# A change to a kernel

A Trainium2 kernel in raw Bass. Each change is traced through the code before it is run; then its result is given, and at the end why.

## The inputs

From the reference program:

~~~python
D_MODEL = 2048
BATCH = 1
SEQ = 256
DEPTH = 2
DEC_BATCH = 8
DEC_SEQ = 8
PAST_LEN = 2048
PAGE_SIZE = 128
N_MIXERS = 2
N_RET_LAYERS = (DEPTH + 1) // 2
N_CONV_LAYERS = DEPTH // 2
N_META = 16
RET_HEADS = 8
RET_DK = D_MODEL // RET_HEADS
RET_DV = 2 * RET_DK
RET_QK = RET_HEADS * RET_DK
RET_V = RET_HEADS * RET_DV
CHUNK = 128
CONV_WIDTH = 3
CONV_E = D_MODEL
ROPE_BASE = 10000.0
LN_EPS = 1e-5
GN_EPS = 1e-6
DEEPNORM_ALPHA = (2.0 * DEPTH) ** 0.25
DEEPNORM_BETA = (8.0 * DEPTH) ** -0.25
kernel_name = "retnet_shortconv_hybrid_step"
_drawn_inputs = setup_inputs
def setup_inputs(seed: int = 0) -> dict:
    key = jax.random.key(seed)
    ks = jax.random.split(key, 13)
    f32 = jnp.float32
    x_prompt = jax.random.normal(ks[0], (BATCH, SEQ, D_MODEL), f32)
    x_sample = jax.random.normal(ks[1], (DEC_BATCH, DEC_SEQ, D_MODEL), f32)
    gam = 1.0 - np.exp2(-5.0 - np.arange(RET_HEADS, dtype=np.float32))
    s_scale = jnp.asarray((1.0 / (1.0 - gam)) ** 0.5, f32)[None, None, :, None, None]
    state_ret = jax.random.normal(ks[2], (N_RET_LAYERS, DEC_BATCH, RET_HEADS, RET_DK, RET_DV), f32) * s_scale
    state_conv = jax.random.normal(ks[3], (N_CONV_LAYERS, DEC_BATCH, CONV_WIDTH - 1, CONV_E), f32)
    meta = jax.random.normal(ks[4], (N_META, D_MODEL), f32)
    w_ret_in = jax.random.normal(ks[5], (N_RET_LAYERS, D_MODEL, 2 * RET_QK + 2 * RET_V), f32) * D_MODEL ** -0.5
    w_ret_out = (jax.random.normal(ks[6], (N_RET_LAYERS, RET_V, D_MODEL), f32)
                 * (2.0 / (RET_V + D_MODEL)) ** 0.5 * DEEPNORM_BETA)
    w_conv_in = jax.random.normal(ks[7], (N_CONV_LAYERS, D_MODEL, 4 * CONV_E), f32) * D_MODEL ** -0.5
    conv_w = jax.random.normal(ks[8], (N_CONV_LAYERS, CONV_WIDTH, CONV_E), f32) * CONV_WIDTH ** -0.5
    w_conv_out = (jax.random.normal(ks[9], (N_CONV_LAYERS, CONV_E, D_MODEL), f32)
                  * (2.0 / (CONV_E + D_MODEL)) ** 0.5 * DEEPNORM_BETA)
    ln_g = 1.0 + 0.02 * jax.random.normal(ks[10], (DEPTH, D_MODEL), f32)
    ln_b = 0.02 * jax.random.normal(ks[11], (DEPTH, D_MODEL), f32)
    return {"x_prompt": x_prompt, "x_sample": x_sample, "state_ret": state_ret, "state_conv": state_conv,
            "meta": meta, "w_ret_in": w_ret_in, "w_ret_out": w_ret_out, "w_conv_in": w_conv_in,
            "conv_w": conv_w, "w_conv_out": w_conv_out, "ln_g": ln_g, "ln_b": ln_b}
def setup_inputs(seed=0):
    import zlib
    import numpy as np
    out = dict(_drawn_inputs(seed))
    spreads = {}
    factors = {}
    for name, (base, spread) in spreads.items():
        noise = np.random.default_rng([zlib.crc32(name.encode()), seed]).standard_normal(out[name].shape)
        drawn = base * np.exp(spread * noise) if base else spread * noise
        out[name] = __import__('jax').numpy.asarray(drawn.astype(out[name].dtype))
    for name, factor in factors.items():
        out[name] = (out[name] * factor).astype(out[name].dtype)
    return out
~~~

## The kernel

This version passes the check below. Parts that the changes do not touch are left out, as marked.

~~~python
import math
from contextlib import ExitStack
import numpy as np
import concourse.bass as bass
from concourse import mybir
F32 = mybir.dt.float32
F32R = mybir.dt.float32r
ALU = mybir.AluOpType
ACT = mybir.ActivationFunctionType
P = 128
D = 2048
KT = D // P
SEQ, META, NB, DSEQ, PAST = 256, 16, 8, 8, 2048
NSAMP = NB * DSEQ
PROMPT = META + SEQ
T = PROMPT + NSAMP
WIDTH = 3
CUT = META - (WIDTH - 1)
N = T - CUT
NOUT = N - (WIDTH - 1)
NP_ = PROMPT - CUT
HEADS, DK, DV = 8, 256, 512
DKB, DVB = DK // P, DV // P
ALPHA = float(np.float32(4.0 ** 0.25))
LN_EPS, GN_EPS = 1e-5, 1e-6
KEY = [(0, 128), (128, 128), (256, 80)]
QRY = [(0, 128 - CUT), (128 - CUT, 128), (256 - CUT, 80)]
SC = [(0, NP_), (128 - CUT, NP_ - (128 - CUT)), (256 - CUT, 80)]
A_AT = [0, NP_ + NSAMP, NP_ + NSAMP + SC[1][1] + NSAMP]
A_LEN = A_AT[2] + 80
M_AT = [0, SC[0][1], SC[0][1] + SC[1][1]]
QD_AT = M_AT[2] + SC[2][1]
KD_AT = QD_AT + NSAMP
TAB = KD_AT + T
HALF = 1024
CPH = 32
RAW = 4
SPL = 2
NE = KT
CPE = 8
HEAD_CH = HEADS * CPH
CONV_CH = NE * CPE
OUT_CH = KT * 2
ROWS_U = 10
FIRST, SUMS, SQS, TURN, LESS = 4, KT - 2, (KT - 2, KT - 2), 3, 13
SLOTS = 8
CENTRE_AT = {30: (0,), 31: (1,)}
CENTRE_CONV = {1: (2, 3, 4), 2: (5, 6, 7, 8), 3: (9, 10, 11, 12), 4: (13, 14, 15)}
CONV_W = WIDTH + 2
QS_AT = {5: (0,), 6: (1,), 7: (2,), 10: (3, 4), 11: (5,), 12: (6, 7), 13: (8,), 14: (9, 10), 15: (11,),
         16: (12, 13), 17: (14,), 18: (15,)}
KV_AT = {25: 0, 29: 1, 33: 2, 37: 3}
KU_AT = {26 + t: t for t in range(16)}
EARLY = (4, 9)
XC = 8
KV_NEXT = 2
KV_CONV = {(2, 0): 0, (2, 5): 1, (3, 2): 2, (3, 7): 3}
KU_CONV = {(2, 1): 0, (2, 2): 1, (2, 3): 2, (2, 4): 3, (2, 6): 4, (2, 7): 5, (3, 0): 6, (3, 1): 7,
           (3, 3): 8, (3, 4): 9, (3, 5): 10, (3, 6): 11, (4, 0): 12, (4, 1): 13, (4, 2): 14, (4, 3): 15}
PLAIN = 5
KS_AT = {17: (0, 1, 2), 18: (3, 4, 5), 19: (6, 7), 20: (8, 9), 21: (10, 11)}
VS_AT = {22: (8, 9, 10, 11), 23: (0, 1, 2), 24: (3, 4, 5), 25: (6, 7)}
C_HI = (1, 1, 0, 0), (1, 0, 1, 0)
SA_AT = {5: 0, 7: 1, 12: 2, 14: 3, 16: 4, 17: 5, 18: 6, 20: 7}
def due(table, i, first=False, last=False):
    own = [(0, table[i])] if i in table and not last else []
    return own + ([(1, table[i + CPH])] if i + CPH in table and not first else [])
class Count:
    def __init__(self, sem, per=1, credit=0):
        self.sem, self.per, self.credit = sem, per, credit
    def at(self, r, j=1, back=0):
        return r * self.per + (j + self.credit - back * self.per)
def hybrid_step(nc, x_t, w_head, w_conv, w_cout, s_in, tables, trig, consts, lnp, cw, cs_in,
                y_t, s_prompt, s_out, cs_out):
    ctx = ExitStack()
    with ctx:
        def sb(name, shape, dt=F32):
            return ctx.enter_context(nc.sbuf_tensor(name, [P] + shape, dt))
        def count(name, per=1, credit=0):
            return Count(ctx.enter_context(nc.semaphore(name)), per, credit)
# ... lines 81 to 86 left out
        lnt = sb("ln_params", [2, 2, KT])
        bank_p = [ctx.enter_context(nc.psum_tensor(f"proj{i}", [P, 512], F32)) for i in range(2)]
        bank_q = ctx.enter_context(nc.psum_tensor("qs", [P, 512], F32))
        bank_r = [ctx.enter_context(nc.psum_tensor(f"side{i}", [P, 512], F32)) for i in range(5)]
# ... lines 91 to 97 left out
        def rb(name, shape, dt=F32):
            return ret.enter_context(nc.sbuf_tensor(name, [P] + shape, dt))
# ... lines 100 to 131 left out
        ln_s4, ln_su, ln_qs, ln_c = (sb(n, [N]) for n in ("ln_first_sum_or_mean", "ln_sum", "ln_square_sum", "ln_first_mean"))
        ln_m = ln_s4
        ln_v, ln_x = sb("ln_var", [3, N]), sb("ln_centred", [SLOTS, N])
# ... lines 135 to 139 left out
        ln_r = ln_v[:, 2]
# ... lines 141 to 183 left out
        def norms(name, per=1, credit=0):
            return [count(f"ln{i}_{name}", per, credit) for i in range(2)]
# ... lines 186 to 188 left out
        n_mean, n_m, n_f, n_sd = norms("mean_done"), norms("mean_read"), norms("var_steps"), norms("std_made")
        n_t, n_t2, n_s, n_h, n_o, n_l = (norms(n) for n in ("less_mean", "less_mean_dve", "scaled", "hi", "y", "lo"))
# ... lines 191 to 199 left out
        def sums_read(n, k):
            return (p_dve.sem, p_dve.at(HEADS - 1, 5 + k)) if n == 0 else (o_read.sem, k + 1)
        def square_used(n, k):
            return (n_qs[n].sem, n_qs[n].at(0, k + 1)) if k < SQS[n] else (n_qp[n].sem, k + 1 - SQS[n])
        def blk(k, n=0):
            c = slice(META if n else CUT, T)
            return acc[:, k, c] if isinstance(k, int) else acc[:, bass.ds(k, 1), c].rearrange("p a n -> p (a n)")
        def cols(ap, n):
            return ap[:, 2 * n:N]
        def conv_done(j, i):
            return j * CPE + (HEAD_CH + SPL + i + 1)
        def out_done(j, i):
            return j * 4 + (HEAD_CH + CONV_CH + SPL + i + 1)
        block = ctx.enter_context(nc.Block())
        def w(src, slot):
            return src[:, slot, :].rearrange("p (k n) -> p k n", k=8)
        @block.sync
        def _(sp):
            def load_chunk(base, r, per, i, src):
                sp.wait_ge(w_l.sem, r * per + (base + i + 1))
                sp.dma_start(w_raw[:, i % RAW, :], src).then_inc(w_in[i % RAW].sem, 16)
# ... lines 221 to 229 left out
            def stack_rows(n, hi, lo, of, st, ps, st_in, ps_in):
                c, f = (n // 2, n % 2) if n < 8 else (n - 8, 0)
                rows = hi if C_HI[of][c] else lo
                if n < 8:
                    t0 = META + f * (NSAMP // 2)
                    sp.dma_start(st[c:P:4, f, :].bitcast(F32), rows[t0:t0 + NSAMP // 2, 2, :].bitcast(F32)).then_inc(st_in.sem, 16)
                else:
                    sp.dma_start(ps[META * c:META * c + META, :].bitcast(F32), rows[0:META, 2, :].bitcast(F32)).then_inc(ps_in.sem, 16)
# ... lines 238 to 271 left out
        def _(pool):
# ... lines 273 to 285 left out
            def store(h, b, back=0):
                pool.wait_ge(s_new.sem, s_new.at(h, 8 * (b // 4) + 4 + b % 4 + 1, back))
                pool.sem_inc(passed.sem, 1)
                pool.dma_start(s_out[b, h - back], sb_[:, b % 4, :, :]).then_inc(sb_out[b % 4].sem, 16)
            def reload(h, b, back=0):
                pool.wait_ge(sb_out[b % 4].sem, sb_out[b % 4].at(h, 16 * (b // 4 + 1), back))
                pool.sem_inc(passed.sem, 1)
                nxt = s_in[b + 4, h - back] if b < NB - 4 else s_in[b + 4 - NB, h + 1 - back]
                pool.dma_start(sb_[:, b % 4, :, :], nxt).then_inc(sb_in[b % 4].sem, 16)
            def norm_zero(n):
                sem, v = sums_read(n, 0)
                pool.wait_ge(sem, v)
                pool.memset(ln_s4[:, :], 0.0)
                pool.memset(ln_qs[:, :], 0.0).then_inc(n_zero[n].sem, 1)
                pool.wait_ge(n_zero[n].sem, 1)
                pool.sem_inc(n_qs[n].sem, n_qs[n].credit)
            def add_sum(n, k):
                sem, v = sums_read(n, k)
                pool.wait_ge(sem, v)
                if k:
                    pool.wait_ge(n_su[n].sem, k)
                src, dst = cols(ln_s4 if k <= FIRST else ln_su, n), cols(ln_s4 if k < FIRST else ln_su, n)
                pool.tensor_tensor(dst, src, blk(k, n), ALU.add).then_inc(n_su[n].sem, 1)
            def add_square(n, slot, made, before):
                pool.wait_ge(n_sq[n].sem, made)
                pool.wait_ge(n_qs[n].sem, before)
                s = cols(ln_qs, n)
                pool.tensor_tensor(s, s, cols(ln_x[:, slot], n), ALU.add).then_inc(n_qs[n].sem, 1)
            def less_mean():
                pool.wait_ge(n_m[1].sem, 1)
                for k in range(LESS):
                    pool.tensor_tensor(blk(k, 1), blk(k, 1), cols(ln_m, 1), ALU.subtract).then_inc(n_t[1].sem, 1)
# ... lines 318 to 333 left out
            def head(h, first, last):
                if not first:
                    rest_of_states(h, False)
                pool.wait_ge(y_ve.sem, y_ve.at(h))
                pool.tensor_tensor(rstd[:, :], gvar[:, :], mhalf[:, :], ALU.pow).then_inc(y_rs.sem, 1)
                if not last:
                    pool.wait_ge(a_f.sem, a_f.at(h, 3))
                    pool.sem_inc(passed.sem, 1)
                    pool.dma_start(tab[:, :], tables[h + 1, :, 0:TAB]).then_inc(tab_in.sem, 16)
                pool.wait_ge(st_read.sem, st_read.at(h, 2))
                pool.sem_inc(passed.sem, 1)
                pool.dma_start(s_prompt[h], pst[:, :, :]).then_inc(st_out.sem, 16)
                if last:
                    norm_zero(0)
                    for k in range(SUMS):
                        add_sum(0, k)
                    for q in range(SQS[0]):
                        add_square(0, q % SLOTS, q + 1, n_qs[0].at(0, q))
                else:
                    for b in range(KV_NEXT):
                        store(h, b)
                    reload(h, 0)
                    pool.wait_ge(st_out.sem, h * 16 + 16)
                    pool.sem_inc(st_free.sem, 1)
# ... lines 358 to 367 left out
            with pool.Fori(3, OUT_CH // 4 - 1) as j:
                for i in range(TURN):
                    add_square(1, i, n_sq[1].at(j, i - 5, 1), n_qs[1].at(j, i - 6, 1))
                for e in range(2):
                    pool.wait_ge(o_read.sem, o_read.at(j, e + 1))
                    pool.wait_ge(n_su[1].sem, 2 * j + e)
                    s = cols(ln_su, 1)
                    pool.tensor_tensor(s, s, blk(2 * j + e, 1), ALU.add).then_inc(n_su[1].sem, 1)
            for q in range(12, SQS[1]):
                add_square(1, q % TURN, q + 1, n_qs[1].at(0, q))
# ... lines 378 to 385 left out
        def _(act):
            def round_chunk(base, r, per, i):
                rounds = per // RAW
                first = base // RAW
                act.wait_ge(w_in[i % RAW].sem, r * (16 * rounds) + 16 * (first + i // RAW + 1))
                act.wait_ge(w_hu.sem, r * per + (base + i + 1))
                act.wait_ge(w_l.sem, r * per + (base + i + 1 - SPL + RAW))
                act.copy(w_hi[:, i % SPL, :], w_raw[:, i % RAW, :]).then_inc(w_h.sem, 1)
            act.sem_inc(st_read.sem, st_read.credit)
            act.wait_ge(touch_set.sem, 1)
            for c in range(XC):
                cs = slice(c * KT // XC, (c + 1) * KT // XC)
                act.wait_ge(x_in[c].sem, 16)
                act.copy(xh[:, cs, 0:T], acc[:, cs, :]).then_inc(x_h.sem, 1)
                if c in (1, 5):
                    round_chunk(0, 0, CPH, c // 4)
            act.wait_ge(zero_set.sem, 1)
            def first_mean():
                act.wait_ge(n_first[1].sem, 1)
                act.activation(cols(ln_c, 1), bank_q[:, 2:N], ACT.Copy, scale=float(KT // FIRST)).then_inc(n_c[1].sem, 1)
            def gained_hi(c):
                for k in (2 * c, 2 * c + 1):
                    act.wait_ge(*sums_read(0, k))
                    act.activation(xh[:, k, CUT:T], blk(k), ACT.Identity, scale=lnt[:, 0, 0, k:k + 1]).then_inc(n_h[0].sem, 1)
            def square(n, slot, made):
                act.wait_ge(n_x[n].sem, made)
                x = cols(ln_x[:, slot], n)
                act.activation(x, x, ACT.Square).then_inc(n_sq[n].sem, 1)
            def head(h, first, last=False):
                act.activation(gate_touch[:, :], gate_touch[:, :], ACT.Silu).then_inc(gate_set.sem, 1)
                def s_round(t):
                    b = t // 2
                    if t % 2 == 0:
                        act.wait_ge(sa_in[b % 2].sem, h * 64 + 16 * (b // 2 + 1))
                    act.wait_ge(s_q.sem, s_q.at(h, t - 1))
                    act.copy(s_hi[:, t % 2, :], sa[:, b % 2, t % 2, :]).then_inc(s_h.sem, 1)
                def z_round(*js):
                    for j in js:
                        act.wait_ge(z_f.sem, z_f.at(h, j + 1))
                        act.copy(z_hi[:, j, :], tmp[:, j % 2, 0:N]).then_inc(z_h.sem, 1)
                def side(i):
                    if first and i == 2:
                        act.wait_ge(con_in.sem, 16)
                        act.copy(fold[:, :], fold_raw).then_inc(fold_set.sem, 1)
                    if i == 4:
                        act.wait_ge(q_rot.sem, q_rot.at(h, 2))
                        act.copy(q_hi, q_raw).then_inc(q_h.sem, 1)
                        act.wait_ge(qs_t.sem, qs_t.at(h))
                        act.copy(qz_rows[:, :, :, 0:8],
                                 tmp[:, 0, 0:DKB * NSAMP].rearrange("p (d b r) -> p d b r", d=DKB, b=NB)
                                 ).then_inc(qz_h.sem, 1)
                    if i == 8:
                        act.wait_ge(k_rot.sem, k_rot.at(h, 2))
                        act.copy(kt_hi, k_raw).then_inc(k_h.sem, 1)
                    if 10 <= i <= 16 and i % 2 == 0:
                        g = 4 + (i - 10) // 2
                        act.wait_ge(w_lu.sem, w_lu.at(h, 2 * g + 2))
                        act.copy(v_t[:, g - 4, :], bank_p[g % 2][:, 0:T]).then_inc(p_act.sem, 1)
                    if i == 12:
                        for m in range(3):
                            rows = KEY[m][1]
                            src = (bank_r[3][0:rows, 256 * m:256 * m + 256] if m < 2 else bank_r[4][0:rows, 0:256])
                            act.wait_ge(kt_done.sem, kt_done.at(h, m + 1))
                            act.copy(k_hi[0:rows, m, :], src).then_inc(kn_h.sem, 1)
                    if i in (13, 14):
                        for m in ((0, 1), (2,))[i - 13]:
# ... lines 452 to 454 left out
                            rows = KEY[m][1]
                            act.copy(a_hi[0:rows, A_AT[m]:A_AT[m] + n], at[0:rows]).then_inc(a_h.sem, 1)
                    if i == 17:
                        for m in range(3):
                            rows = KEY[m][1]
                            act.wait_ge(vt_done.sem, vt_done.at(h, m + 1))
                            act.copy(v_hi[0:rows, m, :], bank_r[m][0:rows, :]).then_inc(vn_h.sem, 1)
                    if 18 <= i <= 24 and i % 2 == 0:
                        g = 8 + (i - 18) // 2
                        act.wait_ge(w_lu.sem, w_lu.at(h, 2 * g + 2))
                        act.activation(gate[:, g - 8, :], bank_p[g % 2][:, 0:N], ACT.Silu).then_inc(p_act.sem, 1)
                    if i == 19:
                        act.wait_ge(s_q.sem, s_q.at(h, 2 * NB))
                        act.copy(y_f[:, 0, :], bank_q[:, :]).then_inc(yf_h.sem, 1)
                    if i == 24:
                        z_round(3)
                    if i in (23, 24):
                        d = i - 23
                        act.wait_ge(st_done.sem, st_done.at(h, d + 1))
                        act.copy(pst[:, d, :], bank_q[:, :]).then_inc(st_read.sem, 1)
                    if i == 23:
                        z_round(0, 1, 2)
                for i in range(CPH):
                    if i > 1 and i - 1 not in EARLY or i == 1 and not first:
                        round_chunk(0, h, CPH, i)
                    if i in EARLY:
                        round_chunk(0, h, CPH, i + 1)
                    side(i)
                    for t in QS_AT.get(i, ()):
                        s_round(t)
                    if last and i == 25:
                        act.wait_ge(ln_in.sem, 16)
                        act.copy(xh[:, :, T:T + 2], lnt[:, :, 0, :].rearrange("p a k -> p k a")).then_inc(gx_h.sem, 1)
                    if last and i >= 26:
                        gained_hi(i - 26)
                round_chunk(0, h, CPH, CPH)
                if last:
                    gained_hi(6)
            head(0, True)
            with act.Fori(1, HEADS - 1) as h:
                head(h, False)
            head(HEADS - 1, False, True)
            def std(n):
                act.wait_ge(n_f[n].sem, 3)
                act.activation(cols(ln_v[:, 1], n), cols(ln_v[:, 0], n), ACT.Sqrt).then_inc(n_sd[n].sem, 1)
            def norm(first):
                act.activation(gate_touch[:, :], gate_touch[:, :], ACT.Sqrt).then_inc(gate_set.sem, 1)
                for k in range(first, KT):
                    square(1, k % TURN, k + 1)
                act.wait_ge(n_mean[1].sem, 1)
                act.copy(cols(ln_m, 1), bank_r[0][:, 2:N]).then_inc(n_m[1].sem, 1)
                std(1)
            def add_bias(k):
                act.activation(blk(k, 1), blk(k, 1), ACT.Identity, bias=lnt[:, 1, 1, k:k + 1]).then_inc(n_o[1].sem, 1)
            def conv_hi(j):
                act.wait_ge(c_m.sem, c_m.at(j))
                act.copy(m_hi[:, bass.ds(j, 1), :].rearrange("p a n -> p (a n)"), m_f[:, :]).then_inc(c_mh.sem, 1)
            def gain_bias(j, q, bank, n, chunk):
                act.wait_ge(w_lu.sem, conv_done(j, chunk))
                act.copy(gb[:, q, :], bank[:, n:n + 2]).then_inc(c_g.sem, 1)
            def c_bias(j):
                act.wait_ge(c_n.sem, c_n.at(j, 1))
                act.activation(c_sb[:, :], c_sb[:, :], ACT.Identity, bias=gb[:, 0, 1:2]).then_inc(c_c.sem, 1)
            def z_gate(j):
                act.wait_ge(c_n.sem, c_n.at(j, 3))
                act.activation(z_sb[:, :], t_z[:, 0:NOUT], ACT.Silu, bias=gb[:, 2, 1:2]).then_inc(c_z.sem, 1)
            def block_bias(j):
                act.wait_ge(n_s[0].sem, n_s[0].at(j))
                b = cwt[:, j, WIDTH + 1:CONV_W] if isinstance(j, int) else w_j[:, WIDTH + 1:CONV_W]
                act.activation(blk(j), blk(j), ACT.Identity, bias=b).then_inc(n_o[0].sem, 1)
            def conv_first():
                for q in CENTRE_AT:
                    for k in CENTRE_AT[q]:
                        square(0, k, k + 1)
                for i in range(CPE):
                    if i:
                        round_chunk(HEAD_CH, 0, CPE, i)
                    if i == 1:
                        gained_hi(7)
                    for k in CENTRE_CONV.get(i, ()):
                        square(0, k % SLOTS, k + 1)
                    if i == 3:
                        act.wait_ge(n_mean[0].sem, 1)
                        act.activation(ln_m[:, :], bank_r[0][:, 0:N], ACT.Copy, scale=-1.0).then_inc(n_m[0].sem, 1)
                        gain_bias(0, 0, bank_p[0], N, 2)
                    if i == 4:
                        act.activation(gate_touch[:, :], gate_touch[:, :], ACT.Sqrt).then_inc(gate_set.sem, 1)
                        gain_bias(0, 1, bank_p[1], N, 3)
                    if i == 6:
                        std(0)
                        act.activation(gate_touch[:, :], gate_touch[:, :], ACT.Silu).then_inc(gate_set.sem, 1)
                        gain_bias(0, 2, bank_r[1], NOUT, 5)
                round_chunk(HEAD_CH, 0, CPE, CPE)
                c_bias(0)
            def conv_first_end():
                gain_bias(0, 3, bank_r[2], NOUT, 7)
                z_gate(0)
# ... lines 552 to 579 left out
            def out_chunks(j):
                for i in range(1, 4 if isinstance(j, int) and j == OUT_CH // 4 - 1 else 5):
                    round_chunk(HEAD_CH + CONV_CH, j, 4, i)
                    if i == 2 and isinstance(j, int) and j == 2:
                        first_mean()
                    if i == 1 and not isinstance(j, int):
                        for q in range(TURN):
                            square(1, q, n_x[1].at(j, q - 5, 1))
# ... lines 588 to 597 left out
        def _(dve):
            f = lambda ap: ap.bitcast(F32)
            TT = dve.tensor_tensor
            def rest_chunk(base, r, per, i):
                dve.wait_ge(w_h.sem, r * per + (base + i + 1))
                dve.wait_ge(w_lu.sem, r * per + (base + i + 1))
                TT(w_lo[:, i % SPL, :], w_raw[:, i % RAW, :], f(w_hi[:, i % SPL, :]), ALU.subtract).then_inc(w_l.sem, 1)
            dve.sem_inc(w_l.sem, w_l.credit)
            dve.sem_inc(p_dve.sem, p_dve.credit)
# ... lines 607 to 609 left out
            for c in range(XC):
                cs = slice(c * KT // XC, (c + 1) * KT // XC)
                dve.wait_ge(x_h.sem, c + 1)
                TT(xl[:, cs, 0:T], acc[:, cs, :], f(xh[:, cs, 0:T]), ALU.subtract).then_inc(x_l.sem, 1)
                if c == 3:
                    rest_chunk(0, 0, CPH, 0)
            rest_chunk(0, 0, CPH, 1)
            for c in range(4):
                dve.wait_ge(x_l.sem, (c + 1) * XC // 4)
                cs = acc[:, 4 * c:4 * c + 4, CUT:T]
                dve.tensor_scalar(cs, cs, ALPHA, None, ALU.mult).then_inc(x_acc.sem, 1)
            dve.wait_ge(x_acc.sem, 4)
            dve.wait_ge(trig_in.sem, 32)
            dve.wait_ge(zero_set.sem, 1)
            add = ALU.add
            def kv_update(h, t, back):
                g, r = t // 4, t % 4
                f, d = g // 2, g % 2
                if d == 0:
                    dve.wait_ge(sb_in[r].sem, sb_in[r].at(h, 16 * (f + 1), back))
                dve.wait_ge(kv_done.sem, kv_done.at(h, g + 1, back))
                dve.wait_ge(sd_set.sem, sd_set.at(h, 1, back))
                s = sb_[:, r, d, :]
                dve.scalar_tensor_tensor(s, s, sd_h[:, :], bank_r[1 + r][:, :], ALU.mult, add).then_inc(s_new.sem, 1)
            def centre(k, slot, free):
                if free is not None:
                    dve.wait_ge(*free)
                dve.wait_ge(n_c[1].sem, 1)
                TT(cols(ln_x[:, slot], 1), blk(k, 1), cols(ln_c, 1), ALU.subtract).then_inc(n_x[1].sem, 1)
            def centre_blocks(ks):
                for k in ks:
                    dve.wait_ge(*sums_read(1, k))
                    centre(k, k % TURN, square_used(1, k - TURN) if k >= TURN else None)
            def centre_first(ks):
                dve.wait_ge(n_first[0].sem, 1)
                dve.wait_ge(ks_in.sem, ks_in.at(HEADS - 1, ks_in.per))
                dve.wait_ge(vs_in.sem, vs_in.at(HEADS - 1, vs_in.per))
                for k in ks:
                    dve.wait_ge(*sums_read(0, k))
                    if k >= SLOTS:
                        dve.wait_ge(*square_used(0, k - SLOTS))
                    dve.scalar_tensor_tensor(ln_x[:, k % SLOTS], bank_q[:, 0:N], -float(KT // FIRST), blk(k), ALU.mult,
                                             add).then_inc(n_x[0].sem, 1)
            def gained_lo(c):
                for k in (2 * c, 2 * c + 1):
                    dve.wait_ge(n_h[0].sem, k + 1)
                    dve.scalar_tensor_tensor(xl[:, k, CUT:T], blk(k), lnt[:, 0, 0, k:k + 1], f(xh[:, k, CUT:T]), ALU.mult,
                                             ALU.subtract).then_inc(n_l[0].sem, 1)
            def head(h, first, last=False):
                def q_or_k(i, bank, raw, t_sem, rot_sem, c0):
# ... lines 660 to 662 left out
                    if i == 0:
                        TT(raw[:, 0, :], src, cos, ALU.mult)
                        TT(raw[:, 1, :], src, sin, ALU.mult).then_inc(p_dve.sem, 1)
                    else:
                        TT(tmp[:, 0, 0:n], src, sin, ALU.mult).then_inc(t_sem.sem, 1)
                        TT(tmp[:, 1, 0:n], src, cos, ALU.mult).then_inc(p_dve.sem, 1)
                        dve.wait_ge(t_sem.sem, t_sem.at(h))
                        TT(raw[:, 0, :], raw[:, 0, :], tmp[:, 0, 0:n], ALU.subtract).then_inc(rot_sem.sem, 1)
                        dve.wait_ge(p_dve.sem, p_dve.at(h, 2 if raw is q_raw else 4))
                        TT(raw[:, 1, :], raw[:, 1, :], tmp[:, 1, 0:n], add).then_inc(rot_sem.sem, 1)
                def s_rest(t):
                    b = t // 2
                    dve.wait_ge(s_h.sem, s_h.at(h, t + 1))
                    dve.wait_ge(s_q.sem, s_q.at(h, t - 1))
                    TT(s_lo[:, t % 2, :], sa[:, b % 2, t % 2, :], f(s_hi[:, t % 2, :]), ALU.subtract).then_inc(s_l.sem, 1)
                def out_read(c):
                    for e in range(2):
                        if e == 0:
                            dve.wait_ge(o_even.sem, o_even.at(h, c + 1))
                        else:
                            dve.wait_ge(w_lu.sem, w_lu.at(h, 24 + c + 1))
                        a = acc[:, 2 * c + e, CUT:T]
                        TT(a, a, bank_p[e][:, 0:N], add).then_inc(p_dve.sem, 1)
                def side(i):
# ... lines 687 to 689 left out
                    if i == 4:
# ... lines 691 to 695 left out
                        qs = tmp[:, 0, 0:DKB * NSAMP].rearrange("p (d n) -> p d n", d=DKB)
                        TT(qs, q_raw[:, :, NP_:N], dec, ALU.mult).then_inc(qs_t.sem, 1)
                        dve.wait_ge(q_h.sem, q_h.at(h))
                        TT(q_lo, q_raw, f(q_hi), ALU.subtract).then_inc(q_l.sem, 1)
                        dve.wait_ge(qz_h.sem, qz_h.at(h))
                        qs4 = qs.rearrange("p d (b r) -> p d b r", b=NB)
# ... lines 702 to 707 left out
                    if i == 8:
                        dve.wait_ge(w_lu.sem, w_lu.at(h, 8))
                        q_or_k(1, bank_p[1], k_raw, k_t, k_rot, 0)
                        dve.wait_ge(k_h.sem, k_h.at(h))
                        TT(kt_lo, k_raw, f(kt_hi), ALU.subtract).then_inc(k_l.sem, 1)
                    if i == 9:
                        dve.wait_ge(k_rot.sem, k_rot.at(h, 2))
                        dec = tab[:, KD_AT:KD_AT + T].unsqueeze(1).to_broadcast([P, DKB, T])
                        TT(k_dec, k_raw, dec, ALU.mult).then_inc(k_d.sem, 1)
                    if i == 12:
                        for m in range(3):
# ... lines 719 to 721 left out
                            o, hi = k_lo[0:rows, m, :], f(k_hi[0:rows, m, :])
                            TT(o, src, hi, ALU.subtract).then_inc(kn_l.sem, 1)
                    if i in (13, 14):
                        ms = ((0, 1), (2,))[i - 13]
                        for m in ms:
# ... lines 727 to 730 left out
                            TT(tmp[0:rows, m % 2, 0:n], bank[0:rows, 0:n], tab[0:rows, M_AT[m]:M_AT[m] + n],
                               ALU.mult).then_inc(a_f.sem, 1)
                        for m in ms:
                            rows, n = KEY[m][1], SC[m][1]
                            at = slice(A_AT[m], A_AT[m] + n)
                            dve.wait_ge(a_h.sem, a_h.at(h, m + 1))
                            TT(a_lo[0:rows, at], tmp[0:rows, m % 2, 0:n], f(a_hi[0:rows, at]), ALU.subtract).then_inc(a_l.sem, 1)
                    if i == 17:
                        for m in range(3):
                            rows = KEY[m][1]
                            dve.wait_ge(vn_h.sem, vn_h.at(h, m + 1))
                            TT(v_lo[0:rows, m, :], bank_r[m][0:rows, :], f(v_hi[0:rows, m, :]), ALU.subtract).then_inc(vn_l.sem, 1)
                    if i == 19:
                        dve.wait_ge(s_new.sem, s_new.at(h, 0))
                        dve.tensor_copy(sd_h[:, :], sdec[:, bass.ds(h, 1)]).then_inc(sd_set.sem, 1)
                        dve.wait_ge(yf_h.sem, yf_h.at(h))
                        TT(y_f[:, 1, :], bank_q[:, :], f(y_f[:, 0, :]), ALU.subtract).then_inc(yf_l.sem, 1)
                    if i in (19, 20):
                        for t in ((0, 1), (2,))[i - 19]:
                            rows = QRY[t][1]
                            dve.wait_ge(y_done.sem, y_done.at(h, t + 1))
                            dve.bn_stats(stat[0:rows, t, :], bank_r[t][0:rows, :]).then_inc(y_st.sem, 1)
                            dve.wait_ge(y_st.sem, y_st.at(h, t + 1))
                            dve.sem_inc(passed.sem, 1)
# ... lines 755 to 758 left out
                    if i == 21:
                        dve.wait_ge(y_rs.sem, y_rs.at(h))
                        for t in range(3):
                            rows = QRY[t][1]
                            dve.tensor_scalar(y_n[0:rows, t, :], bank_r[t][0:rows, :], mv[0:rows, t, 0:1],
                                              rstd[0:rows, t:t + 1], ALU.subtract, ALU.mult).then_inc(y_nm.sem, 1)
                    if i in (23, 24):
                        for j in range(3) if i == 23 else (3,):
                            dve.wait_ge(yt_done.sem, yt_done.at(h, j + 1))
                            dve.wait_ge(p_act.sem, p_act.at(h, 5 + j))
                            if j >= 2:
                                dve.wait_ge(z_l.sem, z_l.at(h, j - 1))
                            TT(tmp[:, j % 2, 0:N], bank_r[j % 3][:, 0:N], gate[:, j, :], ALU.mult).then_inc(z_f.sem, 1)
                            dve.wait_ge(z_h.sem, z_h.at(h, j + 1))
                            TT(z_lo[:, j, :], tmp[:, j % 2, 0:N], f(z_hi[:, j, :]), ALU.subtract).then_inc(z_l.sem, 1)
                    if i >= 25:
                        out_read(i - 25)
                    for back, t in due(KU_AT, i, first, last):
                        kv_update(h, t, back)
                for i in range(CPH):
                    if i == 24:
                        side(i)
                        rest_chunk(0, h, CPH, i)
                    else:
                        if i > 1 or i == 1 and not first:
                            rest_chunk(0, h, CPH, i)
                        side(i)
                    for t in QS_AT.get(i, ()):
                        s_rest(t)
                    if last and i == 25:
                        dve.wait_ge(ln_in.sem, 16)
                        dve.wait_ge(gx_h.sem, 1)
                        TT(xl[:, :, T:T + 2], lnt[:, :, 0, :].rearrange("p a k -> p k a"), f(xh[:, :, T:T + 2]),
                           ALU.subtract).then_inc(gx_l.sem, 1)
                    if last and i >= 26:
                        gained_lo(i - 26)
                    if last and i in CENTRE_AT:
                        centre_first(CENTRE_AT[i])
                rest_chunk(0, h, CPH, CPH)
                out_read(7)
                if last:
                    gained_lo(6)
            head(0, True)
            with dve.Fori(1, HEADS - 1) as h:
                head(h, False)
            head(HEADS - 1, False, True)
            def mean_step(n):
                v = [cols(ln_v[:, i], n) for i in range(3)]
                dve.wait_ge(n_m[n].sem, 1)
                if n == 0:
                    dve.scalar_tensor_tensor(v[1], bank_q[:, 0:N], float(KT // FIRST), ln_m[:, :], ALU.mult, add).then_inc(n_f[n].sem, 1)
                else:
                    TT(v[1], cols(ln_m, n), cols(ln_c, n), ALU.subtract).then_inc(n_f[n].sem, 1)
                dve.wait_ge(n_f[n].sem, 1)
                TT(v[0], v[1], v[1], ALU.mult).then_inc(n_f[n].sem, 1)
            def variance(n, bank):
                v = [cols(ln_v[:, i], n) for i in range(3)]
                dve.wait_ge(n_f[n].sem, 2)
                dve.wait_ge(n_qp[n].sem, KT - SQS[n])
                dve.scalar_tensor_tensor(v[0], bank[:, 2 * n:N], LN_EPS, v[0], add, ALU.subtract).then_inc(n_f[n].sem, 1)
            def over_std(n):
                dve.wait_ge(n_sd[n].sem, 1)
                dve.reciprocal(cols(ln_r, n), cols(ln_v[:, 1], n)).then_inc(n_f[n].sem, 1)
            def norm():
                centre_blocks((15,))
                mean_step(1)
                variance(1, bank_q)
                def less(ks):
                    for k in ks:
                        TT(blk(k, 1), blk(k, 1), cols(ln_m, 1), ALU.subtract).then_inc(n_t2[1].sem, 1)
                less(range(LESS, LESS + 2))
                over_std(1)
                less(range(LESS + 2, KT))
                dve.wait_ge(n_f[1].sem, 4)
                for k in range(KT):
                    if k < LESS:
                        dve.wait_ge(n_t[1].sem, k + 1)
                    else:
                        dve.wait_ge(n_t2[1].sem, k - LESS + 1)
                    dve.scalar_tensor_tensor(blk(k, 1), blk(k, 1), lnt[:, 0, 1, k:k + 1], cols(ln_r, 1), ALU.mult,
                                             ALU.mult).then_inc(n_s[1].sem, 1)
            def read_proj(j, q, bank, out, n):
                dve.wait_ge(c_g.sem, c_g.at(j, q + 1))
                dve.scalar_tensor_tensor(out, ln_m[:, N - n:N], gb[:, q, 0:1], bank[:, 0:n], ALU.mult, add).then_inc(c_t.sem, 1)
            def scale_proj(j, q, out, n):
                dve.wait_ge(c_t.sem, c_t.at(j, q + 1))
                TT(out, out, ln_r[:, N - n:N], ALU.mult).then_inc(c_n.sem, 1)
            def weights(j, n):
                return cwt[:, j, n:n + 1] if isinstance(j, int) else w_j[:, n:n + 1]
            def block_params(j):
                at = bass.ds(j, 1)
                if not isinstance(j, int):
                    dve.wait_ge(n_o[0].sem, n_o[0].at(j, 0))
                    dve.tensor_copy(w_j[:, :], cwt[:, at, :].rearrange("p a b -> p (a b)")).then_inc(c_w.sem, 1)
                dve.tensor_copy(u_s[:, :, 0:2], csi[:, at, :, :].rearrange("p a b c -> p (a b) c")).then_inc(c_st.sem, 1)
            def gated_input(j):
                dve.wait_ge(c_n.sem, c_n.at(j, 2))
                dve.wait_ge(c_c.sem, c_c.at(j))
                bs = lambda ap: ap.rearrange("p (b r) -> p b r", r=DSEQ)
                b = gb[:, 1, 1:2]
                dve.scalar_tensor_tensor(u[:, 0:NP_], t_v[:, 0:NP_], b, c_sb[:, 0:NP_], add, ALU.mult).then_inc(c_v.sem, 1)
                dve.scalar_tensor_tensor(u_s[:, :, 2:], bs(t_v[:, NP_:N]), b, bs(c_sb[:, NP_:N]), add, ALU.mult).then_inc(c_v.sem, 1)
            def taps(j, ns):
                dve.wait_ge(c_v.sem, c_v.at(j, 2))
                dve.wait_ge(c_st.sem, c_st.at(j))
                if not isinstance(j, int):
                    dve.wait_ge(c_w.sem, c_w.at(j) - PLAIN)
                for n in ns:
                    w0 = weights(j, n)
                    for s, (dst, src) in enumerate(((cv[:, 0:SEQ], u[:, n:n + SEQ]), (cv_s, u_s[:, :, n:n + DSEQ]))):
                        if n == 0:
                            dve.tensor_scalar(dst, src, w0, None, ALU.mult).then_inc(c_x.sem, 1)
                        else:
                            dve.wait_ge(c_x.sem, c_x.at(j, 2 * (n - 1) + s + 1))
                            dve.scalar_tensor_tensor(dst, src, w0, dst, ALU.mult, add).then_inc(c_x.sem, 1)
            def conv_state(j):
                at = bass.ds(j, 1)
                dve.tensor_copy(cso[:, at, 0, :].rearrange("p a c -> p (a c)"), u[:, NP_ - 2:NP_]).then_inc(cs_made.sem, 1)
                dve.tensor_copy(cso[:, at, 1:, :].rearrange("p a b c -> p (a b) c"), u_s[:, :, DSEQ:]).then_inc(cs_made.sem, 1)
            def block_norm(j, step):
                if step == 0:
                    TT(blk(j), blk(j), ln_m[:, :], add).then_inc(n_t2[0].sem, 1)
                else:
                    dve.wait_ge(n_t2[0].sem, n_t2[0].at(j))
                    dve.scalar_tensor_tensor(blk(j), blk(j), weights(j, WIDTH), ln_r[:, :], ALU.mult, ALU.mult).then_inc(n_s[0].sem, 1)
            def gated_output(j):
                dve.wait_ge(c_n.sem, c_n.at(j, 4))
                dve.wait_ge(c_z.sem, c_z.at(j))
                dve.scalar_tensor_tensor(b_z[:, :], t_b[:, 0:NOUT], gb[:, 3, 1:2], z_sb[:, :], add, ALU.mult).then_inc(c_b.sem, 1)
                dve.wait_ge(c_b.sem, c_b.at(j))
                dve.wait_ge(c_x.sem, c_x.at(j, 6))
                TT(m_f[:, :], b_z[:, :], cv[:, :], ALU.mult).then_inc(c_m.sem, 1)
            def conv_first():
                for i in range(CPE):
# ... lines 893 to 902 left out
                rest_chunk(HEAD_CH, 0, CPE, CPE)
                dve.wait_ge(n_f[0].sem, 4)
                read_proj(0, 0, bank_p[0], c_sb[:, :], N)
                read_proj(0, 1, bank_p[1], t_v, N)
# ... lines 907 to 961 left out
            def conv_rest(j):
                dve.wait_ge(c_mh.sem, c_mh.at(j))
                at = bass.ds(j, 1)
                sq = lambda ap: ap.rearrange("p a n -> p (a n)")
                TT(sq(m_lo[:, at, :]), m_f[:, :], f(sq(m_hi[:, at, :])), ALU.subtract).then_inc(c_ml.sem, 1)
            conv_first()
            conv(1, conv_first_end)
# ... lines 969 to 973 left out
            def block_read(j, e):
                dve.wait_ge(w_lu.sem, out_done(j, 2 * e + 1))
                a = blk(2 * j + e, 1)
                dve.scalar_tensor_tensor(a, a, ALPHA, bank_p[e][:, 0:NOUT], ALU.mult, add).then_inc(o_read.sem, 1)
            def out_chunks(j):
                for i in range(1, 4 if isinstance(j, int) and j == OUT_CH // 4 - 1 else 5):
                    rest_chunk(HEAD_CH + CONV_CH, j, 4, i)
                    if i == 2:
                        block_read(j, 0)
                    if i == 3 and isinstance(j, int) and j == OUT_CH // 4 - 1:
                        centre_blocks((14,))
                block_read(j, 1)
# ... lines 986 to 1000 left out
            def three(out, a_hi_, a_lo_, b_hi_, b_lo_, start, stop):
                mm(out, a_hi_, b_hi_, start=start, stop=False)
                mm(out, a_hi_, b_lo_, start=False, stop=False)
                return mm(out, a_lo_, b_hi_, start=False, stop=stop)
            def turn(out, src):
                n = src.shape[0]
                return pe.transpose(out, src if src.dtype == F32 else src.bitcast(F32), ident[0:n, 0:n])
# ... lines 1008 to 1023 left out
            def kv_multiply(h, g, back):
                f, d = g // 2, g % 2
                if g:
                    pe.wait_ge(s_new.sem, s_new.at(h, 4 * g, back))
                else:
                    pe.wait_ge(ks_in.sem, ks_in.at(h, ks_in.per, back))
                    pe.wait_ge(vs_in.sem, vs_in.at(h, vs_in.per, back))
                for r in range(4):
                    rows = slice(32 * r, 32 * r + 32)
                    x = mm(bank_r[1 + r][:, :], k_st[rows, f, P * d:P * d + P], v_st[rows, f, :], start=True, stop=True)
                x.then_inc(kv_done.sem, 1)
            def first_mean(n):
                pe.wait_ge(n_su[n].sem, FIRST)
                mm(bank_q[:, 2 * n:N], ones, cols(ln_s4, n), start=True, stop=True).then_inc(n_first[n].sem, 1)
            def head(h, first, last=False):
                def y_turn(*js):
                    pe.wait_ge(y_nm.sem, y_nm.at(h, 3))
                    for j in js:
                        if j == 3:
                            pe.wait_ge(z_f.sem, z_f.at(h, 1))
                        for t, (c0, rows) in enumerate(QRY):
                            x = turn(bank_r[j % 3][:, c0:c0 + rows], y_n[0:rows, t, P * j:P * j + P])
                        x.then_inc(yt_done.sem, 1)
# ... lines 1047 to 1143 left out
                    def lo_rows(e):
                        pe.wait_ge(w_l.sem, w_l.at(h, i + 1))
                        for k in range(DVB):
                            x = mm(bank_p[e][:, 0:N], wl[:, k, P * e:P * e + P], z_hi[:, k, :], start=False, stop=(k == DVB - 1))
                        x.then_inc((o_even if e == 0 else w_lu).sem, 1)
# ... lines 1149 to 1167 left out
                    def ready(k):
                        pe.wait_ge(x_l.sem, (k0 + k) * XC // KT + 1)
# ... lines 1170 to 1183 left out
                def squares(ks):
                    for k in ks:
                        pe.wait_ge(n_sq[n].sem, k + 1)
                        mm(sq, ones, cols(ln_x[:, k % (TURN if n else SLOTS)], n), start=False,
                           stop=(k == KT - 1)).then_inc(n_qp[n].sem, 1)
                def means(ks):
                    for k in ks:
                        pe.wait_ge(*sums_read(n, k))
                        x = mm(mean, ones, blk(k, n), start=False, stop=(k == KT - 1))
                    return x
                def start_squares():
                    pe.wait_ge(n_qs[n].sem, n_qs[n].at(0, SQS[n]))
                    mm(sq, ones, cols(ln_qs, n), start=True, stop=False)
                def start_means():
                    pe.wait_ge(n_su[n].sem, SUMS)
                    mm(mean, ones, cols(ln_su, n), start=True, stop=False)
                return squares, means, start_squares, start_means
            def norm(early):
                squares, means, start_squares, start_means = norm_parts(1, bank_q[:, 2:N])
                if early:
                    start_squares()
                    start_means()
                    means(range(SUMS, KT - 1))
                else:
                    squares(range(SUMS, KT - 1))
                    means((KT - 1,)).then_inc(n_mean[1].sem, 1)
                    squares((KT - 1,))
            def conv(j, at, first, after_first=False):
                def group(i):
                    return (0, 1, 0, 1, 0, 0, 1, 1)[i], 8 * (0, 0, 1, 1, 0, 1, 0, 1)[i]
# ... lines 1214 to 1231 left out
                    def ready(k):
                        pe.wait_ge(n_l[0].sem, k0 + k + 1)
# ... lines 1234 to 1257 left out
                    def ready(k):
                        pe.wait_ge(c_ml.sem, k0 + k + 1)
# ... lines 1260 to 1273 left out
def head_tables():
    pos = np.concatenate([np.arange(PROMPT), np.tile(PAST + np.arange(DSEQ), NB)]).astype(np.float32)
# ... lines 1276 to 1300 left out
def kernel(x_prompt, x_sample, state_ret, state_conv, meta, w_ret_in, w_ret_out,
# ... lines 1302 to 1304 left out
    A = np.asarray
    tables, trig, con = head_tables()
    x = np.concatenate([A(meta), A(x_prompt)[0], A(x_sample).reshape(NSAMP, D)], 0)
    def blocks(wm, rows):
        k, c = wm.shape
        t = wm.reshape(k // (rows * P), rows, P, c // P, P)
        return t.transpose(3, 0, 2, 1, 4).reshape(c // P, k // (rows * P), P, rows * P)
# ... lines 1312 to 1340 left out
    aps = {k: nc.dram_tensor(k, v.shape, F32, kind="ExternalInput").ap() for k, v in ins.items()}
    aps |= {k: nc.dram_tensor(k, s, F32, kind="ExternalOutput").ap() for k, s in outs.items()}
# ... lines 1343 to 1350 left out
~~~

## The check

Each version is built for the chip and then run in the instruction-level simulator with its race detector on. The run must end, and the outputs must be finite and agree with the reference within bounds. A version can fail by a data race, a semaphore race, a deadlock, NaN or inf, wrong values, a read of memory that it has not written, or a refusal by the build. The simulator fills memory that was never written with NaN and refuses most reads of bytes that still belong to an earlier tile. The race detector takes semaphore waits and drains, with what follows from them, as order. Queue order serves between TensorE's matmuls and transposes, except in the row-tile case below; on another engine it does not order a compute instruction's write after an earlier compute instruction's read, whatever the distance. It also counts as data races, when nothing orders them, two engines on one PSUM bank and 32-partition quadrant, reads included; two matmuls from different row tiles of one tiling mode into one bank and quadrant; and two Pool instructions in which different Q7 cores both read or both write the same 16 partitions, the cores being counted from each operand's start partition. A wait on an engine's compute instruction covers its earlier compute instructions. Most reads of SBUF or PSUM bytes last written under another tensor's name are refused, padding included.

## Change 1, to the kernel above

~~~diff
--- before.py
+++ after.py
@@ -804,11 +804,12 @@
             head(HEADS - 1, False, True)
             def mean_step(n):
                 v = [cols(ln_v[:, i], n) for i in range(3)]
-                dve.wait_ge(n_m[n].sem, 1)
                 if n == 0:
+                    dve.wait_ge(n_m[0].sem, 1)
                     dve.scalar_tensor_tensor(v[1], bank_q[:, 0:N], float(KT // FIRST), ln_m[:, :], ALU.mult, add).then_inc(n_f[n].sem, 1)
                 else:
-                    TT(v[1], cols(ln_m, n), cols(ln_c, n), ALU.subtract).then_inc(n_f[n].sem, 1)
+                    dve.wait_ge(n_mean[1].sem, 1)
+                    TT(v[1], bank_r[0][:, 2:N], cols(ln_c, 1), ALU.subtract).then_inc(n_f[1].sem, 1)
                 dve.wait_ge(n_f[n].sem, 1)
                 TT(v[0], v[1], v[1], ALU.mult).then_inc(n_f[n].sem, 1)
             def variance(n, bank):
@@ -818,15 +819,16 @@
                 dve.scalar_tensor_tensor(v[0], bank[:, 2 * n:N], LN_EPS, v[0], add, ALU.subtract).then_inc(n_f[n].sem, 1)
             def over_std(n):
                 dve.wait_ge(n_sd[n].sem, 1)
-                dve.reciprocal(cols(ln_r, n), cols(ln_v[:, 1], n)).then_inc(n_f[n].sem, 1)
+                dve.reciprocal(cols(ln_r, 0) if n == 0 else bank_r[2][:, 2:N], cols(ln_v[:, 1], n)).then_inc(n_f[n].sem, 1)
             def norm():
                 centre_blocks((15,))
                 mean_step(1)
-                variance(1, bank_q)
                 def less(ks):
                     for k in ks:
-                        TT(blk(k, 1), blk(k, 1), cols(ln_m, 1), ALU.subtract).then_inc(n_t2[1].sem, 1)
-                less(range(LESS, LESS + 2))
+                        TT(blk(k, 1), blk(k, 1), bank_r[0][:, 2:N], ALU.subtract).then_inc(n_t2[1].sem, 1)
+                less(range(LESS, LESS + 1))
+                variance(1, bank_q)
+                less(range(LESS + 1, LESS + 2))
                 over_std(1)
                 less(range(LESS + 2, KT))
                 dve.wait_ge(n_f[1].sem, 4)
@@ -835,7 +837,7 @@
                         dve.wait_ge(n_t[1].sem, k + 1)
                     else:
                         dve.wait_ge(n_t2[1].sem, k - LESS + 1)
-                    dve.scalar_tensor_tensor(blk(k, 1), blk(k, 1), lnt[:, 0, 1, k:k + 1], cols(ln_r, 1), ALU.mult,
+                    dve.scalar_tensor_tensor(blk(k, 1), blk(k, 1), lnt[:, 0, 1, k:k + 1], bank_r[2][:, 2:N], ALU.mult,
                                              ALU.mult).then_inc(n_s[1].sem, 1)
             def read_proj(j, q, bank, out, n):
                 dve.wait_ge(c_g.sem, c_g.at(j, q + 1))
~~~

### Trace

1. The diff, hunk by hunk.
 - `mean_step`: the shared `n_m[n]` wait becomes `n_m[0]` for n = 0 and `n_mean[1]` for n = 1. The n = 1 subtract takes `bank_r[0][:, 2:N]` (PSUM) in place of `cols(ln_m, 1)` (SBUF).
 - `over_std`: the n = 1 reciprocal writes `bank_r[2][:, 2:N]` instead of `ln_r`.
 - `norm`: `less` subtracts `bank_r[0][:, 2:N]`. Block 13 moves ahead of `variance(1, bank_q)`, and block 14 stays after it.
 - The final scaling takes `bank_r[2][:, 2:N]` as its second tensor.

2. Shapes and operands. T = 16 + 256 + 64 = 336, CUT = 14, N = 322, NOUT = 320. `bank_r[0][:, 2:N]` is 320 fp32 columns, 1280 bytes, inside one 2 KiB bank. `blk(k, 1)` is `acc[:, k, 16:336]`, also 320 columns, so the shapes agree. Each changed subtract has one PSUM and one SBUF tensor. The final `scalar_tensor_tensor` has `blk` from SBUF, `bank_r[2]` from PSUM and a pointer scalar in SBUF. The Trainium skill's page on PSUM allows a VectorE instruction one PSUM tensor input, pointer scalars not counted. Its fp32 reciprocal into PSUM is a 4-byte write, which is allowed too. These operands are legal.

3. n = 0 path of `mean_step`. The wait `dve.wait_ge(n_m[0].sem, 1)` is what `n_m[n]` gave at n = 0, and the instruction under it is unaltered. The `over_std(0)` destination is `cols(ln_r, 0)`, the same as before. The first normalisation is unaffected.

4. n = 1 path: does the new wait cover the mean itself? The PE's `norm` ends its mean group with `means((KT - 1,)).then_inc(n_mean[1].sem, 1)`, one increment on the last accumulating matmul. The vector engine waits for 1, so the matmuls are complete before the read. The definition of `mean` is in the left-out part of `norm_parts`, but the scalar engine's `act.copy(cols(ln_m, 1), bank_r[0][:, 2:N])`, behind the same semaphore, shows where the mean lies. Thus the read finds finished data; the matmul-to-read edge is closed.

5. What went with the removed wait? The old `n_m[1]` wait was raised by that scalar copy:
 `act.wait_ge(n_mean[1].sem, 1)`
 `act.copy(cols(ln_m, 1), bank_r[0][:, 2:N]).then_inc(n_m[1].sem, 1)`
 The diff leaves both lines in place. The copy therefore still reads `bank_r[0]`, all 128 partitions, as soon as `n_mean[1]` is 1. The vector subtract now starts on the very same condition and reads the same bank and the same four quadrants. Is there any other edge between them?

6. Candidate edges from the copy to the subtract. On the vector engine the printed sequence is `centre_blocks((15,))`, then `mean_step(1)`. The centring of block 15 waits on `sums_read(1, 15)` (`o_read` at 16), on `square_used(1, 12)` and on `n_c[1]` at 1. With SQS[1] = 14, k = 12 is below 14, so `square_used` is `n_qs[1].at(0, 13)`, a Pool addition. That addition follows the thirteenth scalar square, not the copy. `n_c[1]` comes from `first_mean()`, issued in scalar `out_chunks` at j = 2, far earlier. `n_mean[1]` is raised by the PE, whose waits in `norm` are on `o_read`, Pool's sums (`n_su[1]`) and squares. None of these follows the scalar copy.

7. Candidate edges from the subtract to the copy. On the scalar engine `norm` runs squares up to k = 15, and square 15 waits `n_x[1]` at 16. The increment to 16 is the vector's centring of block 15, which precedes the subtract. The copy then waits on `n_mean[1]` only. The subtract's increment is `n_f[1]` to 1, and the scalar engine first looks at `n_f[1]` in `std(1)`, `act.wait_ge(n_f[n].sem, 3)`, which follows the copy. So nothing makes the copy wait for the subtract either.

8. A trip in real numbers: `o_read` reaches 16; the vector engine centres block 15, `n_x[1]` = 16; the PE adds its last mean block and sets `n_mean[1]` = 1. The vector's `TT(v[1], bank_r[0][:, 2:N], ...)` is released; the scalar copy is released by the same count once square 15 is behind it. Both stream 320 columns out of `bank_r[0]`, with no order. The Trainium skill's page on PSUM says that two engines on one bank and quadrant collide, reads against reads included, and that colliding readers mostly get wrong data. The check counts this as a data race.

9. The later readers of `bank_r[0]`. `less(range(13, 14))` comes next and waits on nothing new; the vector has only waited on its own `n_f[1]` at 1 inside `mean_step`. It is likewise unordered with the copy. `variance` waits `n_qp[1]` at KT − SQS = 2, which follows scalar square 15 through `squares((KT - 1,))`; the copy is issued after that square, so this does not cover it either. Only `over_std(1)` closes the matter: `n_sd[1]` is raised by the scalar Sqrt, which follows the copy on the same queue, and a wait on an engine's compute instruction covers its earlier compute instructions. Block 15 is therefore ordered, while the mean subtract and blocks 13 and 14 are not.

10. Does the move of block 13 break counts? `n_t2[1]` still rises 1, 2, 3 for blocks 13, 14, 15, and the final loop waits k − 13 + 1. `n_f[1]` goes subtract 1, square 2, variance 3, reciprocal 4, as before. `std(1)` waits 3, `over_std` follows `n_sd`, so there is no cycle.

11. `bank_r[2]` as the home of the reciprocal. The final loop waits `n_f[1]` at 4 before reading it, and the write carries the `.then_inc`. Every printed access there in `norm` belongs to the vector engine. The earlier use of the bank by `gain_bias(0, 3, bank_r[2], ...)` belongs to the convolution and feeds vector waits on `c_g`. Parts of `conv` and `out` are left out, so that no later user exists is not fully shown; no fault follows from the printed lines.

12. Pool's `less_mean` still waits `n_m[1]` and reads `ln_m` after the scalar copy writes it. Its blocks 0 to 12 are disjoint from the vector's 13 to 15, so that half stays sound.

13. Weighing: operands, counts and the reciprocal bank hold on the printed lines. The fault is the unordered pair on `bank_r[0]`: the scalar copy against the vector subtract and blocks 13 and 14. Lack of order is independent of the schedule, and the race detector counts bank reads by two engines. The forecast is a data race, met first at the mean subtract against the scalar copy.

Verdict before the run: it fails with a data race (chance of passing: 4 in 100).

### Result

The version failed with a data race.

~~~text
PsumBankConflict: PSUM bank conflict (core 0): Activation READ(side0) and the earlier DVE READ(side0) both use PSUM bank 3, partitions 0-31, and nothing orders them: the earlier instruction is DVE instruction #1678 and engine Activation is only synchronized with DVE instructions through #1677.
Prior Instruction I-4635 : DVE TensorTensor wait:S[ln1_mean_done]>=1 out=[dt.float32@ln_var_set+324:[[966, 128], [1, 320]]] in=[dt.float32@side0_set+2:[[512, 128], [1, 320]], dt.float32@ln_first_mean_set+2:[[322, 128], [1, 320]]] op=AluOpType.subtract  update:S[ln1_var_steps]++1
Current Instruction I-2539 : ACT TensorCopy wait:S[ln1_mean_done]>=1 out=[dt.float32@ln_first_sum_or_mean_set+2:[[322, 128], [1, 320]]] in=[dt.float32@side0_set+2:[[512, 128], [1, 320]]]  update:S[ln1_mean_read]++1
~~~

## Trying a fix

Step 5 found this: the message pairs the subtract (DVE #1678, `ln1_mean_done` >= 1) with the scalar copy, both reading `side0`. The repair must order the copy before every vector read. A wait on `n_m[1]` does, and also frees blocks 13 and 14; delaying the copy would hold Pool back.

~~~diff
--- before.py
+++ after.py
@@ -809,5 +809,5 @@
                     dve.scalar_tensor_tensor(v[1], bank_q[:, 0:N], float(KT // FIRST), ln_m[:, :], ALU.mult, add).then_inc(n_f[n].sem, 1)
                 else:
-                    dve.wait_ge(n_mean[1].sem, 1)
+                    dve.wait_ge(n_m[1].sem, 1)
                     TT(v[1], bank_r[0][:, 2:N], cols(ln_c, 1), ALU.subtract).then_inc(n_f[1].sem, 1)
                 dve.wait_ge(n_f[n].sem, 1)
~~~

The copy raises `n_m[1]` after waiting for the finished mean, so the subtract and all three `less` reads follow both. The PSUM operands and the new block order stay. Pool only waits on `n_m[1]`, and the copy waits on nothing later from the vector engine, so no cycle appears. The remaining risk is the reciprocal in `bank_r[2]`, whose earlier or later users may lie in left-out lines; printed convolution reads there are already awaited, so a pass is likely. Chance of passing: 91 in 100.

The patched version passed the check.

The pass confirms that `dve.wait_ge(n_m[1].sem, 1)` orders the copy before the subtract and the `less` reads; the version was not run on a chip. It cures the fault and gives up the subtract's start before the copy ends, keeping PSUM operands and block order. "The repair must order the copy before every vector read" is too strong: a copy that waited for the subtract and for blocks 13 and 14 would also remove the race, since block 15 already follows the copy. The reciprocal's move was not tested alone.

## Why change 1 failed

The rule that decides the case stands in the check: two engines on one PSUM bank and 32-partition quadrant race when nothing orders them, reads included. Before change 1, `dve.wait_ge(n_m[n].sem, 1)` put the subtract after the scalar copy, and the vector engine took the mean from SBUF. The Trainium skill's PSUM page says that overlapping reads there raise `PSUM_COLLISION`, so on a chip the values read can be wrong (not run).

The trace in hindsight. Step 5 decided it, by finding the scalar copy left on the condition that now releases the subtract; steps 6 and 7 excluded an order either way. One slip in step 9: "the vector has only waited on its own `n_f[1]` at 1 inside `mean_step`"; that function also waits for `n_mean[1]` at 1, though nothing new comes after the subtract except `n_f[1]`. Step 4 placed the mean without the left-out part of `norm_parts`; the message's `side0_set+2` confirms the place that both engines read. Step 11 left later users of `bank_r[2]` open; the patched version keeps that use, so the check found no conflict there.

To carry over. When a read moves from an SBUF copy to the PSUM bank it was copied from, check whether the copying engine still reads that bank, and whether the dropped wait on the copy was the only order between the two engines.
